# A change to a kernel

A Trainium2 kernel in Tile. Each change is traced through the code before it is run; then its result is given, and at the end why.

## The inputs

From the reference program:

~~~python
D_MODEL = 1024
BATCH = 1
SEQ = 1024
DEPTH = 1
FOX_HEADS = 8
FOX_HEAD_DIM = 64
FOX_WIDTH = FOX_HEADS * FOX_HEAD_DIM
Q_BLOCK = 128
FORGET_BIAS_INIT = 5.0
GMLP_GROUPS = 8
GMLP_GROUP_DIM = 64
GMLP_WIDTH = GMLP_GROUPS * GMLP_GROUP_DIM
GMLP_CHUNK = 128
N_EXPERTS = 32
TOP_K = 4
D_FF = D_MODEL
SWIGLU_LIMIT = 7.0
SWIGLU_ALPHA = 1.702
MOE_BLOCK = 128
PLE_DIM = 256
LN_EPS = 1e-5
DEEPNORM_ALPHA = (2.0 * DEPTH) ** 0.25
DEEPNORM_BETA = (8.0 * DEPTH) ** -0.25
OFF_Q = 0
OFF_K = OFF_Q + FOX_WIDTH
OFF_V = OFF_K + FOX_WIDTH
OFF_F = OFF_V + FOX_WIDTH
OFF_U = OFF_F + FOX_HEADS
OFF_GV = OFF_U + GMLP_WIDTH
OFF_GA = OFF_GV + GMLP_WIDTH
OFF_GB = OFF_GA + D_MODEL
D_IN_PROJ = OFF_GB + D_MODEL
SPLIT_POINTS = (OFF_K, OFF_V, OFF_F, OFF_U, OFF_GV, OFF_GA, OFF_GB)
kernel_name = 'hybrid_fox_gmlp_moe_block'
_first_inputs = setup_inputs
_narrow_inputs = setup_inputs
~~~

The reference program's inputs, by name, type and shape:

~~~text
x: float32 [1, 1024, 1024]
p: float32 [1, 1, 1024, 256]
w_in: float32 [1, 1024, 4616]
b_in: float32 [1, 4616]
gmlp_ln_g: float32 [1, 512]
gmlp_ln_b: float32 [1, 512]
w_spatial: float32 [1, 8, 128, 128]
b_spatial: float32 [1, 8, 128]
w_branch_a: float32 [1, 512, 1024]
w_branch_b: float32 [1, 512, 1024]
w_out: float32 [1, 1024, 1024]
b_out: float32 [1, 1024]
ln1_g: float32 [1, 1024]
ln1_b: float32 [1, 1024]
w_router: float32 [1, 1024, 32]
b_router: float32 [1, 32]
w_gate_up: float32 [1, 32, 1024, 2048]
b_gate_up: float32 [1, 32, 2048]
w_down: float32 [1, 32, 1024, 1024]
b_down: float32 [1, 32, 1024]
ln2_g: float32 [1, 1024]
ln2_b: float32 [1, 1024]
w_ple: float32 [1, 256, 1024]
w_ple_gate: float32 [1, 1024, 1024]
b_ple_gate: float32 [1, 1024]
ln3_g: float32 [1, 1024]
ln3_b: float32 [1, 1024]
~~~

## The kernel

This version passes the check below. Parts that the changes do not touch are left out, as marked.

~~~python
import math
from contextlib import ExitStack
import concourse.bass as bass
import concourse.tile as tile
from concourse import mybir
from concourse.bass import ds
from concourse._compat import with_exitstack
FT = mybir.dt.float32
F16 = mybir.dt.float16
BF = mybir.dt.bfloat16
I32 = mybir.dt.int32
U32 = mybir.dt.uint32
AF = mybir.ActivationFunctionType
OP = mybir.AluOpType
AX = mybir.AxisListType
ET = mybir.EngineType
P = 128
T = 1024
D = 1024
NB = T // P
KB = D // P
E = 32
H = 8
WS = 256.0
ALPHA = 2.0 ** 0.25
SEL = 64.0
EPS = 1e-5
OFF_V, OFF_U, OFF_GV, OFF_GA, OFF_GB = 1024, 1544, 2056, 2568, 3592
WIN = [256, 232, 208, 192, 180, 176, 168, 164, 160, 156, 150, 144, 138, 134, 130, 128,
       128, 128, 126, 124, 124, 120, 118, 114, 110, 108, 104, 102, 100, 98, 92, 88]
ORDER = [0, 16, 20, 17, 6, 15, 19, 3, 28, 25, 29, 1, 30, 22, 8, 21, 9, 27, 31, 10, 26, 7, 11, 23, 2, 24, 4, 13, 18, 14,
         5, 12]
N_T8, N_T4, N_T2 = 15, 16, 4
class Pipe:
    def __init__(self):
# ... lines 36 to 41 stand in the diff
            f(*args)
    def drain(self):
        while self.q:
            self.tick()
class K:
# ... lines 47 to 51 left out
        self.ps = pool("ps", space=bass.MemoryType.PSUM)
    def t8(self, shape, dtype, name):
        return self.arena.tile(shape, dtype, tag="t8", name=name, bufs=N_T8)
    def t4(self, shape, dtype, name):
        return self.arena.tile(shape, dtype, tag="t4", name=name, bufs=N_T4)
    def t2(self, shape, dtype, name):
        return self.arena.tile(shape, dtype, tag="t2", name=name, bufs=N_T2)
    def small(self, shape, dtype, name, bufs=2):
        return self.const.tile(shape, dtype, tag=name, name=name, bufs=bufs)
    def bank(self, shape=None):
        return self.ps.tile(shape or [P, 512], FT, tag="bank", name="bank", bufs=8)
    def row(self, t, src):
        self.nc.gpsimd.dma_start(t, bass.AP(tensor=src.tensor, offset=src.offset, ap=[[0, P], [1, t.shape[-1]]]))
    def split(self, hi, lo, src, scale):
        nc = self.nc
        nc.scalar.activation(hi, src, AF.Copy, scale=scale)
        nc.vector.scalar_tensor_tensor(lo, src, scale, hi, op0=OP.mult, op1=OP.subtract)
    def stage(self, parts, cols=256, st=None):
        st = st or (self.t4 if cols <= 128 else self.t8)([P, KB, cols], FT, "stage")
        for sl, src in parts:
            self.nc.sync.dma_start(st[(slice(None), *sl) if isinstance(sl, tuple) else (slice(None), sl)], src)
        return st
    def unit(self, st, cols=256, u=None):
# ... lines 75 to 95 stand in the diff
    def norm(self, x, n, g, b, eps=EPS):
        nc = self.nc
        mean, (y, c) = self.moments(x, n, eps)
        r = self.small([P, 1], FT, "nr", 4)
        nc.vector.tensor_scalar(r, y, c, None, op0=OP.mult)
        nc.vector.scalar_tensor_tensor(x, x, mean, g, op0=OP.subtract, op1=OP.mult)
        nc.vector.scalar_tensor_tensor(x, x, r, b, op0=OP.mult, op1=OP.add)
    def dump(self, name, ap):
        if self.dbg and name in self.dbg:
            self.nc.sync.dma_start(self.dbg[name], ap)
def consts(k):
# ... lines 107 to 121 left out
    k.sel = c.tile([P, P], F16, name="sel")
# ... lines 123 to 129 left out
def w_in_unit(k, c0, cols=256):
    w = k.a["w_in"]
    return k.stage([(slice(0, KB), w[0, :, c0:c0 + cols].rearrange("(k p) c -> p k c", p=P))], cols)
def three(nc, ps, n, lhs, rhs):
    for b in range(n):
        (lh, ll), (rh, rl) = lhs(b), rhs(b)
# ... lines 136 to 141 stand in the diff
    tc, nc, a = k.tc, k.nc, k.a
    b_in = a["b_in"][0]
    x = a["x"][0]
    xT = [[k.t8([P, 4, T], F16, "xT") for _ in range(2)] for _ in range(2)]
    xt = lambda sl: lambda b: tuple(xT[s][b // 4][:, b % 4, sl] for s in range(2))
# ... lines 147 to 150 left out
    def put_x(i):
        for h in range(2):
            pt = k.bank()
# ... lines 154 to 161 left out
    st = [w_in_unit(k, OFF_V, 260)]
# ... lines 163 to 168 left out
    rows = k.t2([32, P], FT, "rows")
# ... lines 170 to 174 left out
    units = {}
# ... lines 176 to 196 left out
        def fin():
            k.split(vh[:, i], vl[:, i], vf[:, :512], 1.0)
            nc.vector.tensor_scalar(f[:, i], vf[:, 512:520], 1.0 / WS, None, op0=OP.mult)
        p.at(1, fin)
    st = []
# ... lines 202 to 233 left out
    QS = 8.0 * WS * WS
    w8 = k.t2([P, 4, NB, H], FT, "w8")
    w8 = [w8[:, j] for j in range(4)]
    cd = tc.dram_tile([H, T], FT, name="c_dram")
# ... lines 238 to 249 left out
    def c2():
# ... lines 251 to 262 left out
        cN = k.t4([H, T], FT, "cN")
        nc.vector.tensor_scalar(cN, cT, -QS, None, op0=OP.mult)
        nc.sync.dma_start(cd, cN)
    p.at(2, c1)
    p.at(5, c2)
# ... lines 268 to 281 stand in the diff
                hs = slice(64 * h, 64 * h + 64)
                for r in range(2):
                    rs = slice(64 * r, 64 * r + 64)
                    if which == 0:
                        nc.sync.dma_start(s[0][rs, h, sl], tmp[hs, r])
# ... lines 287 to 294 stand in the diff
        for g in range(8):
            nc.vector.tensor_tensor(wsp[:, g], wsp[:, g], k.trilm, op=OP.mult)
        def t():
            for h in range(2):
                pt = k.bank()
                for j in range(4):
                    nc.tensor.transpose(pt[:, j * P:(j + 1) * P], wsp[:, 4 * h + j], k.identf)
# ... lines 302 to 310 stand in the diff
                st.append(qk_stage(1))
        else:
            spatial_weights()
    ug, vg, sg = {}, {}, {}
    def g_half(i, which):
# ... lines 316 to 318 left out
        ps = k.bank()
        for s in range(2):
            three(nc, ps[:, 256 * s:256 * s + 256], KB, xt(tok(i)), pair(units[("g0", "g1", "u0", "u1")[2 * which + s]]))
        dst, b = (vg[i], bg) if which == 0 else (ug[i], bu)
        def fin():
            nc.vector.scalar_tensor_tensor(dst, ps, 1.0 / WS, b, op0=OP.mult, op1=OP.add)
            nc.scalar.activation(dst, dst, AF.Gelu_apprx_tanh)
# ... lines 326 to 334 left out
        ps = k.bank()
# ... lines 336 to 339 left out
        def fin():
            nc.vector.scalar_tensor_tensor(
                s.rearrange("p (g d) -> p g d", g=8), ps.rearrange("p (g d) -> p g d", g=8),
                1.0 / (4.0 * WS), bsp[:, :, None].to_broadcast([P, 8, 64]), op0=OP.mult, op1=OP.add)
            nc.vector.tensor_tensor(s, s, ug[i], op=OP.mult)
        p.at(1, fin)
        p.at(3, g_out, i, s)
    def g_out(i, s):
        pt = k.bank()
        for j in range(4):
            nc.tensor.transpose(pt[:, j * P:(j + 1) * P], s[:, j * P:(j + 1) * P], k.identf)
        pt = pt.rearrange("p (j t) -> p j t", j=4)
        p.at(1, lambda: k.split(sT[0][:, :, tok(i)], sT[1][:, :, tok(i)], pt, 1.0))
    for i in range(NB):
        for which in range(2):
            p.tick()
            g_half(i, which)
        if i == 1:
            units["qk", 1] = k.unit(st.pop(0))
            st.append(qk_stage(2))
    aT = [k.t8([P, 4, T], F16, "aT") for _ in range(2)]
# ... lines 361 to 369 stand in the diff
        s = stacks[c]
        for b in range(0, n, 512):
            w = min(512, n - b)
            ps = k.bank()
            diag = b + w == n
            qs = s[0][:, hh, i * P:(i + 1) * P]
            nc.tensor.matmul(ps[:, :w], qs, s[1][:, hh, b:b + w], start=True, stop=False)
            if diag:
# ... lines 378 to 390 stand in the diff
            nb = min(4, i + 1 - b0)
# ... lines 392 to 399 stand in the diff
        if c not in att:
            att[c] = k.t4([P, NB, P], FT, "att")
        ps = k.bank()[:, :64]
        sl = slice(h * 64, (h + 1) * 64)
        three(nc, ps, i + 1, pair(pT), lambda b: (vh[:, b, sl], vl[:, b, sl]))
# ... lines 405 to 408 left out
    def a_out(c, q):
        for h in range(2):
            pt = k.bank()
            for j in range(4):
                nc.tensor.transpose(pt[:, j * P:(j + 1) * P], att[c][:, 4 * h + j], k.identf)
# ... lines 414 to 422 stand in the diff
            items += [(2 * c, NB - 1 - j), (2 * c + 1, j)]
        last.add(items[-1])
    q = Pipe()
    tga, early = {}, []
    fill = []
    for n, it in enumerate(items):
# ... lines 429 to 434 left out
        if r == 2 and c < 2:
# ... lines 436 to 438 left out
            else:
                st.append(w_in_unit(k, OFF_GA))
        if r == 2 and c == 2:
            tg = k.t8([P, 2, T], FT, "tga")
            gu = k.unit(st.pop(0))
# ... lines 444 to 455 stand in the diff
        c0 = P * j
        out = []
        if j >= 2:
            out.append(w_in_unit(k, OFF_GA + c0, P))
        out.append(w_in_unit(k, OFF_GB + c0, P))
        out.append(k.stage([(slice(4 * n, 4 * n + 4), w[:, c0:c0 + P].rearrange("(k p) c -> p k c", p=P))
                            for n, w in enumerate((wa, wb))], P))
        return out
    def merge(j, half, tgs, pss):
        for n in range(2):
            nc.vector.scalar_tensor_tensor(tgs[n], tgs[n], 1.0, pss[n], op0=OP.add, op1=OP.mult)
# ... lines 467 to 509 stand in the diff
    k.ple = k.tc.dram_tile([T, D], FT, name="ple_dram")
    box = {}
    def load():
        st = k.t8([P, KB, 256], FT, "stage")
        nc.sync.dma_start(st.rearrange("p (k a) c -> p k (a c)", k=2), a["w_ple"][0].rearrange("(k p) c -> p k c", p=P))
        box["st"] = st
        st = k.t8([P, KB, 256], FT, "stage")
        nc.sync.dma_start(st, a["p"][0, 0].rearrange("(i p) c -> p i c", p=P))
        box["p"] = st
    def prep():
        box["u"] = k.unit(box.pop("st")).rearrange("p s (k a) c -> p s k (a c)", k=2)
        box["pT"] = k.t8([P, 2, 2, T], F16, "pT")
    def turn(i):
        pt = k.bank()
        for j in range(4):
            nc.tensor.transpose(pt[:, j * P:(j + 1) * P], box["p"][:, i + j // 2, (j % 2) * P:(j % 2 + 1) * P], k.identf)
        pt = pt.rearrange("p (i k t) -> p k i t", i=2, k=2)
        sl = slice(i * P, (i + 2) * P)
        hi, lo = (box["pT"][:, s, :, sl].rearrange("p k (i t) -> p k i t", i=2) for s in range(2))
        def fin():
# ... lines 530 to 544 stand in the diff
    nc = k.nc
    t = k.t2([P, D], F16, name)
    r = k.t4([1, D], FT, "brow")
    s = 1024.0 / SEL
    nc.gpsimd.dma_start(r, src)
    nc.gpsimd.memset(t, 0.0)
    nc.scalar.activation(t[0:1], r, AF.Copy, scale=s)
    nc.vector.scalar_tensor_tensor(t[32:33], r, s, t[0:1], op0=OP.mult, op1=OP.subtract)
    return t
def w_out_stage(k, n):
    return k.stage([(slice(0, KB), k.a["w_out"][0][:, 256 * n:256 * n + 256].rearrange("(k p) c -> p k c", p=P))])
def mid(k, mT, uo, windows, p):
# ... lines 557 to 560 left out
    bout = row_halves(k, a["b_out"], "bout")
# ... lines 562 to 572 left out
    nc.scalar.activation(bds, bd, AF.Copy, scale=16.0)
# ... lines 574 to 583 left out
    ones = c.tile([P, P], F16, name="ones")
    nc.vector.memset(ones, 1.0)
    tris = c.tile([P, P], F16, name="tris")
# ... lines 587 to 589 left out
    for q, (r, _) in enumerate(windows):
# ... lines 591 to 604 left out
    def load(i):
        h1[i] = k.t4([P, D], FT, "h1")
        nc.sync.dma_start(h1[i], a["x"][0, i * P:(i + 1) * P, :])
# ... lines 608 to 621 stand in the diff
            if n2:
# ... lines 623 to 629 stand in the diff
            pt = k.bank()
            for j in range(4):
                b = 4 * h + j
                nc.tensor.transpose(pt[:, j * P:(j + 1) * P], h1[i][:, b * P:(b + 1) * P], k.identf)
            o, s = t[:, 4 * h:4 * h + 4], pt.rearrange("p (j t) -> p j t", j=4)
            if h:
                nc.vector.tensor_copy(o, s)
            else:
                nc.scalar.activation(o, s, AF.Copy)
        p.at(1, logits, i, t)
    def logits(i, t):
        ps = k.bank()
        for b in range(KB):
# ... lines 643 to 649 stand in the diff
        nc.vector.max(top, lo)
        nc.vector.max_index(idx, top, lo)
        g4, idf, w = k.small([P, 4], FT, "g4"), k.small([P, 4], FT, "idf"), k.small([P, 2], FT, "gw")
# ... lines 653 to 663 left out
    def gates(i):
        pg = k.bank()
        nc.tensor.transpose(pg[:E, :P], G[:, i], k.identf)
        sl = slice(i * P, (i + 1) * P)
        def fin():
            nc.scalar.activation(gst[0:32, sl], pg[:E, :P], AF.Copy, scale=GS)
            nc.scalar.activation(gst[64:96, sl], pg[:E, :P], AF.Copy, scale=GS)
            nc.vector.scalar_tensor_tensor(gst[32:64, sl], pg[:E, :P], GS, gst[0:32, sl], op0=OP.mult, op1=OP.subtract)
        p.at(1, fin)
        p.at(2, fill.append, lambda: start(i))
# ... lines 674 to 681 left out
    bgu = [k.t4([E, D], FT, "bgu") for _ in range(2)]
    for h in range(2):
        nc.gpsimd.dma_start(bgu[h], a["b_gate_up"][0, :, h * D:(h + 1) * D])
    fill = []
# ... lines 686 to 688 left out
    for i in range(NB):
        for n2 in range(2):
            p.tick()
            mix(i, n2)
            if i + 2 < NB and n2:
                load(i + 2)
            if (i, n2) == (0, 1):
                pl_load()
            if (i, n2) == (2, 1):
# ... lines 698 to 711 stand in the diff
    step()
    pcn = k.bank()
    for b in range(NB):
        nc.tensor.matmul(pcn[:E, :E], ones[:, :E], gm[:, b], start=b == 0, stop=b == NB - 1)
    for b in range(NB):
        nc.tensor.matmul(pcn[:E, E:E + 1], gm[:, b], ones[:, 0:1], start=b == 0, stop=b == NB - 1)
    key, kcol, cnt = c.tile([E, E], FT, name="key"), c.tile([E, 2], FT, name="kcol"), c.tile([E, 2], FT, name="cnt")
    nc.vector.scalar_tensor_tensor(key, pcn[:E, :E], 32.0, iota[:E], op0=OP.mult, op1=OP.subtract)
# ... lines 720 to 727 stand in the diff
    nc.vector.tensor_copy(perm2[E:], perm)
    step()
    po = k.bank()
    nc.tensor.matmul(po[:1, :E], iotap[:E], perm, start=True, stop=True)
# ... lines 732 to 741 left out
        nc.tensor.matmul(prv[:, b], gst[0:64, b * P:(b + 1) * P], perm2, start=True, stop=True)
    k.place = c.tile([P, NB, E], FT, name="place")
# ... lines 744 to 753 stand in the diff
    for b in range(NB):
        for b2 in range(b):
            nc.tensor.matmul(ppv[:, b], ones, mr[:, b2], start=b2 == 0, stop=False)
        nc.tensor.matmul(ppv[:, b], tris, mr[:, b], start=b == 0, stop=True)
# ... lines 758 to 770 stand in the diff
    tc, nc, c = k.tc, k.nc, k.const
    wrow = c.tile([1, E], FT, name="wrow")
    for r, w in enumerate(windows):
# ... lines 774 to 789 stand in the diff
    nc.vector.tensor_scalar(num2, k.iota1[:E, :NB], ps[:E, 4:5], None, op0=OP.add)
    nc.vector.tensor_tensor(num2, num2, act, op=OP.mult)
    oh = k.t4([E, NB, N_OVER], F16, "ohv")
    nc.vector.tensor_tensor(oh, k.iota1[:E, None, :N_OVER].to_broadcast([E, NB, N_OVER]),
                            num2[:, :, None].to_broadcast([E, NB, N_OVER]), op=OP.is_equal)
    vals = c.tile([E, NB, 4], F16, name="ovals")
    nc.vector.memset(vals, 0.0)
# ... lines 797 to 805 stand in the diff
    k.over_f = tc.dram_tile([N_OVER, 4], FT, name="over_f_dram")
    k.over_i = tc.dram_tile([N_OVER, 4], I32, name="over_i_dram")
# ... lines 808 to 810 left out
def moe(k, windows, rest):
# ... lines 812 to 815 left out
    R = len(windows)
    windows = {q: w for q, (_, w) in enumerate(windows)}
# ... lines 818 to 820 left out
    def expert(r):
        if r not in reg:
# ... lines 823 to 828 stand in the diff
    seq = []
    for r in range(R + 1):
        if r < R:
            for u in range(4):
# ... lines 833 to 850 stand in the diff
        return [(w0, min(P, windows[r] - w0)) for w0 in range(0, windows[r], P)]
    idx, gate, xg, xgT, hT, ys = {}, {}, {}, {}, {}, {}
    def onehot(r, place):
        W = windows[r]
# ... lines 855 to 893 left out
        pt = k.bank()
# ... lines 895 to 897 left out
        src = pt.rearrange("p (j t) -> p j t", j=4)[:, :, :n]
        hi, lo = (t[:, s, 4 * h:4 * h + 4, w0:w0 + n] for s in range(2))
        def fin():
            nc.scalar.activation(hi, src, AF.Copy, scale=16.0)
            nc.vector.scalar_tensor_tensor(lo, src, 16.0, hi, op0=OP.mult, op1=OP.subtract)
        p.at(1, fin)
    def s1(kind, r, u, p):
        W = windows[r]
        un, x = units.pop((kind, r, u)), xgT[r]
        ps = k.bank([P, 2, 256])
# ... lines 908 to 915 left out
    zs = {}
    def take(kind, r, u, ps, p):
        W = windows[r]
# ... lines 919 to 922 left out
        for c in range(2):
            nc.scalar.activation(z[:, k0 + c], ps[:, c, :W], AF.Identity,
                                 bias=bias_of(r, 2 * u + c + 4 * k0), scale=1.0 / (16.0 * WS))
        g, up = z[:, 0:2], z[:, 2:4]
        if kind == "g":
# ... lines 928 to 934 stand in the diff
        def glu1():
            nc.scalar.activation(s, g, AF.Sigmoid, scale=1.702)
            nc.vector.tensor_scalar(up, up, 7.0, -7.0, op0=OP.min, op1=OP.max)
            nc.vector.scalar_tensor_tensor(up, up, 1.0, g, op0=OP.add, op1=OP.mult)
# ... lines 939 to 948 left out
        sl = slice(half * 512, half * 512 + 512)
# ... lines 950 to 959 left out
    def s2(r, u, p):
        W = windows[r]
# ... lines 962 to 976 left out
        ps = k.bank([P, 2, 256])
        for c in range(2):
            o = ps[:, c, :W]
            for b in range(KB):
                wh, wl = (un[:, s, b, c * P:(c + 1) * P] for s in range(2))
# ... lines 982 to 985 left out
        def back():
            for w0, n in win(r):
                if u % 2 == 0:
                    yps[r, w0] = k.bank()
                pt = yps[r, w0]
                for c in range(2):
                    o = (2 * (u % 2) + c) * P
                    nc.tensor.transpose(pt[:n, o:o + P], yt[:, c, w0:w0 + n], k.identf)
                if u % 2:
# ... lines 995 to 1020 stand in the diff
                find(r + 3, pipe)
        else:
            s1(kind, r, u, pipe)
            if r == 0 and (kind, u) == ("g", 0):
                find(2, pipe)
            if u >= 2 and r + 1 < R:
                i = 2 * (u - 2) + (kind == "u")
                ws = win(r + 1)
# ... lines 1029 to 1035 stand in the diff
        ti, tf = k.small([1, 4], I32, "over_i", 1), k.small([P, 4], FT, "over_f", 1)
        nc.sync.dma_start(ti, k.over_i[ds(it, 1), :])
        nc.sync.dma_start(tf, k.over_f[ds(it, 1), :].to_broadcast([P, 4]))
        e = nc.values_load(ti[0:1, 0:1], engines=[ET.SP], min_val=0, max_val=E - 1)
        sel = k.small([P, E], FT, "over_s", 1)
# ... lines 1041 to 1049 left out
        for h in range(2, 4):
            half = k.small([P, NB], FT, "over_h", 1)
# ... lines 1052 to 1054 left out
        choose(k.obias, k.bias, 16)
        p = Pipe()
        oh = onehot(OVER, lambda b: place[:, b:b + 1])
        gather(OVER, pick(OVER, oh, lambda b: val[:, b]))
# ... lines 1059 to 1064 stand in the diff
            units[kind, OVER, u] = k.unit(weights(kind, e, u, st[m % 2]), 256, un[m % 2])
            if kind == "d":
                p.drain()
                s2(OVER, u, p)
            else:
                s1(kind, OVER, u, p)
                p.tick()
        p.drain()
# ... lines 1073 to 1095 stand in the diff
        pt = k.bank()
        for j in range(4):
            b = 4 * h + j
            nc.tensor.transpose(pt[:, j * P:(j + 1) * P], h2[i][:, b * P:(b + 1) * P], k.identf)
        pt = pt.rearrange("p (j t) -> p j t", j=4)
        k.split(hs[i][:, 0, 4 * h:4 * h + 4], hs[i][:, 1, 4 * h:4 * h + 4], pt, 4.0)
    def gate(i, n2):
        if n2 == 0:
            zs[i] = k.t4([P, D], FT, "zg")
# ... lines 1105 to 1145 stand in the diff
    k = K(ctx, tc, a, out, dbg)
    windows = [(r, (windows or WIN)[r]) for r in ORDER]
    p = Pipe()
    mT, uo = pre(k, p)
    if phases > 1:
        rest = mid(k, mT, uo, windows, p)
    if phases > 2:
        us = moe(k, windows, rest)
# ... lines 1154 to 1163 left out
    arrays, args = {}, {}
# ... lines 1165 to 1167 left out
        args[name] = nc.dram_tensor(f"in_{name}_dram", arr.shape, mybir.dt.from_np(arr.dtype), kind="ExternalInput").ap()
# ... lines 1169 to 1173 left out
~~~

## The check

Each version is built for the chip and then run in the instruction-level simulator with its race detector on. The run must end, and the outputs must be finite and agree with the reference within bounds. A version can fail by a data race, a semaphore race, a deadlock, NaN or inf, wrong values, a read of memory that it has not written, or a refusal by the build. The simulator fills memory that was never written with NaN and refuses most reads of bytes that still belong to an earlier tile. Tile gives a tile its slot at its first write; tiles of one tag take their slots in the order in which the code first writes them, while other ready work may be reordered; a deadlock over slots is found when the kernel is built. The race detector takes semaphore waits and drains, with what follows from them, as order. Queue order serves between TensorE's matmuls and transposes, except in the row-tile case below; on another engine it does not order a compute instruction's write after an earlier compute instruction's read, whatever the distance. It also counts as data races, when nothing orders them, two engines on one PSUM bank and 32-partition quadrant, reads included; two matmuls from different row tiles of one tiling mode into one bank and quadrant; and two Pool instructions in which different Q7 cores both read or both write the same 16 partitions, the cores being counted from each operand's start partition. A wait on an engine's compute instruction covers its earlier compute instructions. Most reads of SBUF or PSUM bytes last written under another tensor's name are refused, padding included.

## Change 1, to the kernel above

~~~diff
--- before.py
+++ after.py
@@ -36,6 +36,8 @@
         self.n, self.q = 0, {}
     def at(self, delay, f, *args):
         self.q.setdefault(self.n + delay, []).append((f, args))
+    def first(self, delay, f, *args):
+        self.q.setdefault(self.n + delay, []).insert(0, (f, args))
     def tick(self):
         self.n += 1
         for f, args in self.q.pop(self.n, []):
@@ -75,21 +77,23 @@
         u = u or (self.t4 if cols <= 128 else self.t8)([P, 2, KB, cols], F16, "unit")
         self.split(u[:, 0], u[:, 1], st, WS)
         return u
-    def rsqrt(self, v):
-        nc = self.nc
-        b, t, y = (self.small([P, 1], d, n, 4) for d, n in ((I32, "rs_b"), (FT, "rs_t"), (FT, "rs_y")))
-        nc.vector.tensor_scalar(b, v.bitcast(I32), 1, None, op0=OP.logical_shift_right)
-        nc.vector.tensor_scalar(y.bitcast(I32), b, -1.0, 1597463007.0, op0=OP.mult, op1=OP.add)
+    def rsqrt(self, v, eng=None):
+        eng = eng or self.nc.vector
+        b, t, y = (self.small([P, 1], d, n, 2) for d, n in ((I32, "rs_b"), (FT, "rs_t"), (FT, "rs_y")))
+        self.nc.vector.tensor_scalar(b, v.bitcast(I32), 1, None, op0=OP.logical_shift_right)
+        self.nc.vector.tensor_scalar(y.bitcast(I32), b, -1.0, 1597463007.0, op0=OP.mult, op1=OP.add)
         for c in (3.0, 12.0, 768.0):
-            nc.vector.tensor_scalar(t, y, y, v, op0=OP.mult, op1=OP.mult)
-            nc.vector.scalar_tensor_tensor(y, t, c, y, op0=OP.subtract, op1=OP.mult)
+            eng.tensor_scalar(t, y, y, v, op0=OP.mult, op1=OP.mult)
+            eng.tensor_scalar(y, t, c, y, op0=OP.subtract, op1=OP.mult)
         return y, -1.0 / 8192.0
-    def moments(self, x, n, eps=EPS):
+    def moments(self, x, n, eps=EPS, s=None):
         nc = self.nc
         k = n // 512
-        s, m, v = (self.small(sh, FT, nm) for sh, nm in (([P, 2, 6], "bn_s"), ([P, 2], "bn_m"), ([P, 1], "bn_v")))
-        for i in range(k):
-            nc.vector.bn_stats(s[:, i], x[:, i * 512:(i + 1) * 512])
+        m, v = (self.small(sh, FT, nm) for sh, nm in (([P, 2], "bn_m"), ([P, 1], "bn_v")))
+        if not s:
+            s = self.small([P, 2, 6], FT, "bn_s")
+            for i in range(k):
+                nc.vector.bn_stats(s[:, i], x[:, i * 512:(i + 1) * 512])
         nc.vector.bn_aggr(m, s[:, :k])
         nc.vector.tensor_scalar(v, m[:, 1:2], eps, None, op0=OP.add)
         return m[:, 0:1], self.rsqrt(v)
@@ -136,6 +140,19 @@
         nc.tensor.matmul(ps, lh, rh, start=b == 0, stop=False)
         nc.tensor.matmul(ps, lh, rl, start=False, stop=False)
         nc.tensor.matmul(ps, ll, rh, start=False, stop=b == n - 1)
+def pieces(nc, bank, n, lhs, rhs, fin):
+    box = []
+    def part(b0):
+        if not b0:
+            box.append(bank())
+        for b in range(b0, b0 + 2):
+            (lh, ll), (rh, rl) = lhs(b), rhs(b)
+            nc.tensor.matmul(box[0], lh, rh, start=b == 0, stop=False)
+            nc.tensor.matmul(box[0], lh, rl, start=False, stop=False)
+            nc.tensor.matmul(box[0], ll, rh, start=False, stop=b == n - 1)
+        if b0 + 2 == n:
+            fin(box[0])
+    return [lambda b0=b0: part(b0) for b0 in range(0, n, 2)]
 def pair(t, *sl):
     return lambda b: tuple(t[(slice(None), s, b, *sl)] for s in range(2))
 def pre(k, p):
@@ -268,14 +285,12 @@
     stacks = {}
     def qk_group(c, which, half):
         sl = slice(half * 512, half * 512 + 512)
-        ps = k.bank()
-        three(nc, ps, KB, pair(units["qk", c], slice(which * P, which * P + P)), xt(sl))
         bias = bqk[:, 4 * which + c:4 * which + c + 1]
-        tmp = k.t2([P, 2, 512], F16, "qk_tmp")
-        if half == 0 and which == 0:
-            stacks[c] = [k.t4([P, 2, T], F16, "stack") for _ in range(3)]
-        s = stacks[c]
-        def fin():
+        def fin(ps):
+            tmp = k.t2([P, 2, 512], F16, "qk_tmp")
+            if half == 0 and which == 0:
+                stacks[c] = [k.t4([P, 2, T], F16, "stack") for _ in range(3)]
+            s = stacks[c]
             nc.scalar.activation(tmp[:, 0], ps, AF.Identity, bias=bias)
             nc.vector.scalar_tensor_tensor(tmp[:, 1], ps, bias, tmp[:, 0], op0=OP.add, op1=OP.subtract)
             for h in range(2):
@@ -287,8 +302,9 @@
                     else:
                         for v in range(2):
                             nc.sync.dma_start(s[1 + v][rs, h, sl], tmp[hs, v])
-        p.at(1, fin)
-    qk_groups = lambda c: [lambda w=w, hf=hf: qk_group(c, w, hf) for w in range(2) for hf in range(2)]
+        return pieces(nc, k.bank, KB, pair(units["qk", c], slice(which * P, which * P + P)), xt(sl),
+                      lambda ps: p.at(1, fin, ps))
+    qk_groups = lambda c: [g for w in range(2) for hf in range(2) for g in qk_group(c, w, hf)]
     sT = [k.t8([P, 4, T], F16, "sT") for _ in range(2)]
     wspT = k.t4([P, 2, 8, P], F16, "wspT")
     def spatial_weights():
@@ -302,9 +318,10 @@
                 pt = pt.rearrange("p (j t) -> p j t", j=4)
                 k.split(wspT[:, 0, 4 * h:4 * h + 4], wspT[:, 1, 4 * h:4 * h + 4], pt, WS)
         p.at(1, t)
-    for n, g in enumerate(qk_groups(0)):
+    for n in range(4):
         p.tick()
-        g()
+        for g in qk_group(0, *divmod(n, 2)):
+            g()
         if n < 3:
             units[("g1", "u0", "u1")[n]] = k.unit(st.pop(0))
             if n == 1:
@@ -361,9 +378,10 @@
     crow, att = {}, {}
     def a_qk(h, i, q):
         c, hh = divmod(h, 2)
-        if h not in crow:
-            crow[h] = k.t4([P, T], FT, "crow")
-            nc.sync.dma_start(crow[h], cd[h:h + 1, :].to_broadcast([P, T]))
+        if c not in crow:
+            crow[c] = k.t8([P, 2, T], FT, "crow")
+            for j in range(2):
+                nc.sync.dma_start(crow[c][:, j], cd[2 * c + j:2 * c + j + 1, :].to_broadcast([P, T]))
         n = (i + 1) * P
         lg = k.t4([P, T], FT, "lg")
         mx, sm = k.small([P, 2], FT, "mx", 4), k.small([P, 2], FT, "sm", 8)
@@ -378,13 +396,13 @@
                 nc.tensor.matmul(ps[:, w - P:w], k.identb, k.causal, start=False, stop=False)
             nc.tensor.matmul(ps[:, :w], qs, s[2][:, hh, b:b + w], start=False, stop=True)
             nc.vector.tensor_tensor_reduce(
-                out=lg[:, b:b + w], in0=ps[:, :w], in1=crow[h][:, b:b + w], scale=-1.0 / QS,
+                out=lg[:, b:b + w], in0=ps[:, :w], in1=crow[c][:, hh, b:b + w], scale=-1.0 / QS,
                 scalar=mx[:, 0:1] if b else 3e38, op0=OP.add, op1=OP.min,
                 accum_out=mx[:, 1:2] if b else mx[:, 0:1])
         m = mx[:, 1:2] if n > 512 else mx[:, 0:1]
-        nc.scalar.activation(lg[:, :n], lg[:, :n], AF.Exp, bias=m, scale=-1.0, accum_out=sm[:, 0:1])
-        q.at(1, lambda: nc.vector.reciprocal(sm[:, 1:2], sm[:, 0:1]))
-        q.at(2, a_tr, h, i, lg, sm[:, 1:2], q)
+        q.at(1, lambda: nc.scalar.activation(lg[:, :n], lg[:, :n], AF.Exp, bias=m, scale=-1.0, accum_out=sm[:, 0:1]))
+        q.at(2, lambda: nc.vector.reciprocal(sm[:, 1:2], sm[:, 0:1]))
+        q.at(3, a_tr, h, i, lg, sm[:, 1:2], q)
     def a_tr(h, i, lg, rinv, q):
         pT = k.t4([P, 2, NB, P], F16, "pT")
         for b0 in range(0, i + 1, 4):
@@ -392,8 +410,10 @@
             pt = k.bank()
             for j in range(nb):
                 nc.tensor.transpose(pt[:, j * P:(j + 1) * P], lg[:, (b0 + j) * P:(b0 + j + 1) * P], k.identf)
-            pt = pt.rearrange("p (j t) -> p j t", j=4)
-            k.split(pT[:, 0, b0:b0 + nb], pT[:, 1, b0:b0 + nb], pt[:, :nb], WS)
+            pt = pt.rearrange("p (j t) -> p j t", j=4)[:, :nb]
+            hi, lo = (pT[:, s, b0:b0 + nb] for s in range(2))
+            nc.scalar.activation(hi, pt, AF.Copy, scale=WS)
+            q.at(1, nc.vector.scalar_tensor_tensor, lo, pt, WS, hi, OP.mult, OP.subtract)
         q.at(2, a_pv, h, i, pT, rinv, q)
     def a_pv(h, i, pT, rinv, q):
         c, hh = divmod(h, 2)
@@ -414,9 +434,10 @@
             sl = slice(h * 512, (h + 1) * 512)
             q.at(1, k.split, aT[0][:, c, sl], aT[1][:, c, sl], pt.rearrange("p (j t) -> p j t", j=4), 16.0)
     def gate_group(u, o, j, g, half, dst):
-        ps = k.bank()
-        three(nc, ps, KB, pair(u, slice(o, o + P)), xt(slice(half * 512, half * 512 + 512)))
-        p.at(1, lambda: nc.scalar.activation(dst, ps, AF.Tanh, bias=bgate[:, 8 * g + j:8 * g + j + 1], scale=0.5 / WS))
+        def fin(ps):
+            nc.scalar.activation(dst, ps, AF.Tanh, bias=bgate[:, 8 * g + j:8 * g + j + 1], scale=0.5 / WS)
+        return pieces(nc, k.bank, KB, pair(u, slice(o, o + P)), xt(slice(half * 512, half * 512 + 512)),
+                      lambda ps: p.at(1, fin, ps))
     items, last = [], set()
     for c in range(4):
         for j in range(NB):
@@ -444,12 +465,13 @@
             for j in range(2):
                 for half in range(2):
                     tga[j, half] = tg[:, j, half * 512:half * 512 + 512]
-                    early.append(lambda j=j, half=half: gate_group(gu, j * P, j, 0, half, tga[j, half]))
+                    early += gate_group(gu, j * P, j, 0, half, tga[j, half])
         q.tick()
         p.tick()
         a_qk(*it, q)
-        if r % 4 == 1 and fill:
-            fill.pop(0)()
+        for _ in range(2 if r < 3 else 1):
+            if fill:
+                fill.pop(0)()
     mT = [[k.t8([P, 4, T], F16, "mT") for _ in range(2)] for _ in range(2)]
     wa, wb = a["w_branch_a"][0], a["w_branch_b"][0]
     def branch_stage(j):
@@ -467,43 +489,58 @@
         nc.vector.scalar_tensor_tensor(tgs[0], tgs[0], 1.0 / 16, tgs[1], op0=OP.mult, op1=OP.add)
         sl = slice(half * 512, half * 512 + 512)
         k.split(mT[0][j // 4][:, j % 4, sl], mT[1][j // 4][:, j % 4, sl], tgs[0], 4.0 / 512)
+    wo = {0: w_out_stage(k, 0)}
     uo = []
-    wo = [w_out_stage(k, 0)]
+    def w_out(n):
+        uo.append(k.unit(wo.pop(n)))
+        if n < 3:
+            wo[n + 1] = w_out_stage(k, n + 1)
     sts = {0: branch_stage(0)}
     us = {0: [k.unit(s, P) for s in sts.pop(0)]}
     sts[1] = branch_stage(1)
-    for n in range(6):
-        q.tick()
-    for j in range(KB):
-        for half in range(2):
-            sl = slice(half * 512, half * 512 + 512)
-            u = us[j]
-            tgs = [tga[j, half] if j < 2 else k.t2([P, 512], FT, "tg"), k.t2([P, 512], FT, "tg")]
+    tgs = {}
+    def gates(j, half):
+        if j < 2:
+            tgs[j, half] = [tga[j, half], k.t4([P, 512], FT, "tg")]
+        else:
+            t = k.t4([P, 2, 512], FT, "tg")
+            tgs[j, half] = [t[:, 0], t[:, 1]]
+            for g in gate_group(us[j][-3], 0, j, 0, half, tgs[j, half][0]):
+                g()
             p.tick()
             q.tick()
-            if j >= 2:
-                gate_group(u[-3], 0, j, 0, half, tgs[0])
-                p.tick()
-                q.tick()
-            gate_group(u[-2], 0, j, 1, half, tgs[1])
+        for g in gate_group(us[j][-2], 0, j, 1, half, tgs[j, half][1]):
+            g()
+    def branches(j, half):
+        sl = slice(half * 512, half * 512 + 512)
+        pss = []
+        for src, b0 in ((aT, 0), (sT, 4)):
+            pss.append(k.bank())
+            three(nc, pss[-1], 4, lambda b: pair(us[j][-1])(b0 + b), lambda b: (src[0][:, b, sl], src[1][:, b, sl]))
+        p.at(1, merge, j, half, tgs.pop((j, half)), pss)
+    for j in range(KB + 1):
+        for half in range(2):
             p.tick()
             q.tick()
-            if half == 0 and j + 1 < KB:
-                us[j + 1] = [k.unit(s, P) for s in sts.pop(j + 1)]
-                if j + 2 < KB:
-                    sts[j + 2] = branch_stage(j + 2)
-            pss = []
-            for src, b0 in ((aT, 0), (sT, 4)):
-                pss.append(k.bank())
-                three(nc, pss[-1], 4, lambda b: pair(u[-1])(b0 + b), lambda b: (src[0][:, b, sl], src[1][:, b, sl]))
-            p.at(1, merge, j, half, tgs, pss)
-        del us[j]
-        if j == 2:
-            uo.append(k.unit(wo.pop()))
-            wo.append(w_out_stage(k, 1))
-    uo.append(k.unit(wo.pop()))
-    wo = [w_out_stage(k, n) for n in (2, 3)]
-    uo += [k.unit(s) for s in wo]
+            if j < KB:
+                gates(j, half)
+            if half == 0:
+                if j + 1 < KB:
+                    us[j + 1] = [k.unit(s, P) for s in sts.pop(j + 1)]
+                    if j + 2 < KB:
+                        sts[j + 2] = branch_stage(j + 2)
+                elif j == KB:
+                    w_out(3)
+            elif j in (4, 5, 7):
+                w_out(len(uo))
+            p.tick()
+            q.tick()
+            if j == 1:
+                q.drain()
+            if j:
+                branches(j - 1, half)
+        us.pop(j - 1, None)
+    p.tick()
     return mT, uo
 def ple_proj(k, p):
     nc, a = k.nc, k.a
@@ -530,15 +567,19 @@
             for kk in range(2):
                 k.split(hi[:, kk], lo[:, kk], pt[:, kk], 16.0)
         p.at(1, fin)
-    def tile_(i):
+    def tile_(i, h):
         u = box["u"]
-        o = k.t4([P, D], FT, "ple")
-        for h in range(2):
-            ps = k.bank()
-            three(nc, ps, 2, pair(box["pT"], slice(i * P, (i + 1) * P)), pair(u, slice(h * 512, h * 512 + 512)))
+        if h == 0:
+            box[i] = k.t4([P, D], FT, "ple")
+        o = box[i]
+        ps = k.bank()
+        three(nc, ps, 2, pair(box["pT"], slice(i * P, (i + 1) * P)), pair(u, slice(h * 512, h * 512 + 512)))
+        def fin():
             nc.scalar.activation(o[:, h * 512:(h + 1) * 512], ps, AF.Copy, scale=1.0 / (16.0 * WS))
-        nc.gpsimd.dma_start(k.ple[i * P:(i + 1) * P, :], o)
-    return load, prep, [lambda i=i: turn(i) for i in range(0, NB, 2)], [lambda i=i: tile_(i) for i in range(NB)]
+            if h:
+                nc.gpsimd.dma_start(k.ple[i * P:(i + 1) * P, :], box.pop(i))
+        p.at(1, fin)
+    return load, prep, [lambda i=i: turn(i) for i in range(0, NB, 2)], [lambda i=i, h=h: tile_(i, h) for i in range(NB) for h in range(2)]
 GS = 2.0 ** 14
 AS = 16.0 * GS
 def row_halves(k, src, name):
@@ -608,14 +649,14 @@
     def mix(i, n2):
         ps = k.bank()
         sl = slice(n2 * 512, n2 * 512 + 512)
-        nc.tensor.matmul(ps, k.sel, bout[:, sl], start=True, stop=False)
         for n in range(2):
             o = ps[:, n * 256:(n + 1) * 256]
             for b in range(KB):
                 (mh, ml), (wh, wl) = (mT[s][b // 4][:, b % 4, i * P:(i + 1) * P] for s in range(2)), pair(uo[2 * n2 + n])(b)
-                nc.tensor.matmul(o, mh, wh, start=False, stop=False)
+                nc.tensor.matmul(o, mh, wh, start=b == 0, stop=False)
                 nc.tensor.matmul(o, mh, wl, start=False, stop=False)
-                nc.tensor.matmul(o, ml, wh, start=False, stop=n == 1 and b == KB - 1)
+                nc.tensor.matmul(o, ml, wh, start=False, stop=False)
+            nc.tensor.matmul(o, k.sel, bout[:, n2 * 512 + n * 256:n2 * 512 + n * 256 + 256], start=False, stop=True)
         x = h1[i][:, sl]
         def fin():
             nc.vector.scalar_tensor_tensor(x, x, ALPHA * 4.0 * WS, ps, op0=OP.mult, op1=OP.add)
@@ -623,7 +664,7 @@
                 k.norm(h1[i], D, g1, b1, EPS * (4.0 * WS) ** 2)
                 nc.sync.dma_start(k.h1d[i * P:(i + 1) * P, :], h1[i])
                 p.at(2, turn, i)
-        p.at(1, fin)
+        (p.at if i + 1 < NB else p.first)(1, fin)
     def turn(i):
         t = k.t4([P, KB, P], FT, "h1T")
         for h in range(2):
@@ -643,7 +684,7 @@
             nc.tensor.matmul(ps[:, :E], t[:, b], wr[:, b], start=b == 0, stop=b == KB - 1)
         p.at(1, choose, i, ps)
     def choose(i, ps):
-        lo = k.small([P, E], FT, "lo")
+        lo = k.small([P, E], FT, "lo", 1)
         nc.vector.tensor_tensor(lo, ps[:, :E], br, op=OP.add)
         k.dump(f"lo{i}", lo)
         top, idx = k.small([P, 8], FT, "top"), k.small([P, 8], U32, "idx")
@@ -698,14 +739,15 @@
                 pl_prep()
                 fill += pl_turns
                 fill += pl_tiles
-            if n2 == 0 and fill and i < 7:
+            if fill and i < 7:
                 fill.pop(0)()
     def step(n=1):
+        p.tick()
         for _ in range(n):
-            p.tick()
             if fill:
                 fill.pop(0)()
-    step(5)
+    for n in (3, 2, 1, 1, 1):
+        step(n)
     k.dump("G", G)
     gm = k.small([P, NB, E], F16, "gm", 1)
     nc.vector.tensor_scalar(gm, G, 0.0, None, op0=OP.is_gt)
@@ -720,8 +762,8 @@
     nc.vector.scalar_tensor_tensor(kcol[:, 0:1], pcn[:E, E:E + 1], 32.0, iotap[:E], op0=OP.mult, op1=OP.subtract)
     nc.vector.tensor_copy(cnt[:, 0:1], pcn[:E, E:E + 1])
     nc.vector.tensor_copy(cnt[:, 1:2], iotap[:E])
-    gt, rank = c.tile([E, E], FT, name="gt"), c.tile([E, 1], FT, name="rank")
-    nc.vector.tensor_scalar(gt, key, kcol[:, 0:1], None, op0=OP.is_gt, op1=OP.add, accum_out=rank)
+    rank = c.tile([E, 1], FT, name="rank")
+    nc.vector.tensor_scalar(key, key, kcol[:, 0:1], None, op0=OP.is_gt, op1=OP.add, accum_out=rank)
     perm, perm2 = c.tile([E, E], FT, name="perm"), c.tile([64, E], F16, name="perm2")
     nc.vector.tensor_scalar(perm, qrank, rank, None, op0=OP.is_equal)
     nc.vector.tensor_copy(perm2[:E], perm)
@@ -744,10 +786,6 @@
     mr = k.small([P, NB, E], F16, "gm", 1)
     nc.vector.tensor_scalar(mr, prv, 0.0, None, op0=OP.is_gt)
     k.split(k.val[:, :, 2], k.val[:, :, 3], prv, 1.0)
-    pb = k.bank()
-    for n in range(16):
-        nc.tensor.matmul(pb[:, n * E:(n + 1) * E], bgu[n // 8][:, (n % 8) * P:(n % 8 + 1) * P], perm,
-                         start=True, stop=True)
     step()
     pp = k.bank()
     ppv = pp[:, :NB * E].rearrange("p (b e) -> p b e", b=NB)
@@ -758,13 +796,16 @@
     nc.vector.scalar_tensor_tensor(k.place, ppv, 1.0, mr, op0=OP.add, op1=OP.mult)
     k.dump("place", k.place)
     k.bias = c.tile([P, 16, E], FT, name="bias")
-    nc.scalar.activation(k.bias, pb.rearrange("p (n e) -> p n e", n=16), AF.Copy)
-    k.dump("bias", k.bias)
     def rest():
-        while fill:
+        pb = k.bank()
+        for n in range(16):
+            nc.tensor.matmul(pb[:, n * E:(n + 1) * E], bgu[n // 8][:, (n % 8) * P:(n % 8 + 1) * P], perm,
+                             start=True, stop=True)
+        nc.scalar.activation(k.bias, pb.rearrange("p (n e) -> p n e", n=16), AF.Copy)
+        k.dump("bias", k.bias)
+        for _ in range(3):
             step()
-        p.drain()
-        overflow(k, [w for _, w in windows], ones, tris)
+        return step, p, overflow(k, [w for _, w in windows], ones, tris)
     return rest
 N_OVER = 64
 def overflow(k, windows, ones, tris):
@@ -774,16 +815,20 @@
         nc.gpsimd.memset(wrow[:, r:r + 1], float(w))
     one = c.tile([1, 1], FT, name="one")
     nc.vector.memset(one, 1.0)
+    yield
     ps = k.bank()
     nc.tensor.matmul(ps[:E, 0:1], wrow, one, start=True, stop=True)
+    yield
     first = c.tile([E, NB], FT, name="first")
     nc.gpsimd.iota(first, pattern=[[P, NB]], base=0, channel_multiplier=0, allow_small_or_imprecise_dtypes=True)
     nc.vector.tensor_scalar(first, first, ps[:E, 0:1], None, op0=OP.add)
     act, num, n16 = c.tile([E, NB], FT, name="act"), c.tile([E, 1], FT, name="num"), c.tile([E, 1], F16, name="n16")
     nc.vector.tensor_scalar(act, first, k.rcnt[:, 0:1], None, op0=OP.is_lt, op1=OP.add, accum_out=num)
     nc.vector.tensor_copy(n16, num)
+    yield
     nc.tensor.matmul(ps[:E, 4:5], tris[:E, :E], n16, start=True, stop=True)
     nc.tensor.matmul(ps[:1, 8:9], n16, ones[:E, 0:1], start=True, stop=True)
+    yield
     k.n_over = c.tile([1, 1], I32, name="n_over")
     nc.vector.tensor_copy(k.n_over, ps[:1, 8:9])
     num2 = c.tile([E, NB], FT, name="num2")
@@ -797,9 +842,11 @@
     nc.vector.tensor_copy(vals[:, :, 0], k.rcnt[:, 1:2].to_broadcast([E, NB]))
     nc.vector.tensor_copy(vals[:, :, 1], k.iotap[:E].to_broadcast([E, NB]))
     nc.vector.tensor_copy(vals[:, :, 2], first)
+    yield
     po = k.bank()
     for j in range(NB):
         nc.tensor.matmul(po[:N_OVER, :4], oh[:, j], vals[:, j], start=j == 0, stop=j == NB - 1)
+    yield
     tf, ti = c.tile([N_OVER, 4], FT, name="otf"), c.tile([N_OVER, 4], I32, name="oti")
     nc.vector.tensor_copy(tf, po[:N_OVER, :4])
     nc.vector.tensor_copy(ti, po[:N_OVER, :4])
@@ -823,6 +870,8 @@
             reg[r] = nc.values_load(k.order[0:1, r:r + 1], engines=[ET.SP], min_val=0, max_val=E - 1)
         return reg[r]
     def weights(kind, e, u, st=None):
+        if kind == "w":
+            return k.stage([(slice(0, KB), a["w_ple_gate"][0][:, 256 * u:256 * u + 256].rearrange("(k p) c -> p k c", p=P))])
         c0 = 256 * u + (D if kind == "u" else 0)
         w = (wdn if kind == "d" else wgu)[ds(e, 1), :, c0:c0 + 256]
         return k.stage([(slice(0, KB), w.rearrange("o (k p) c -> p (o k) c", p=P))], 256, st)
@@ -833,18 +882,23 @@
                 seq += [("g", r, u), ("u", r, u)]
         if r:
             seq += [("d", r - 1, u) for u in range(4)]
+    loads = seq + [("w", R, u) for u in range(4)]
     staged, units = {}, {}
-    def stage(n):
-        if n < len(seq):
-            kind, r, u = seq[n]
-            staged[n] = weights(kind, expert(r), u)
+    def stage(n, wait=False):
+        if n < len(loads):
+            kind, r, u = loads[n]
+            st = None
+            if wait:
+                st = k.t8([P, KB, 256], FT, "stage")
+                nc.gpsimd.memset(st[0:1, 0, 0:1], 0.0)
+            staged[n] = weights(kind, expert(r) if r < R else None, u, st)
     def high(n):
-        if n < len(seq):
-            units[seq[n]] = k.t8([P, 2, KB, 256], F16, "unit")
-            nc.scalar.activation(units[seq[n]][:, 0], staged[n], AF.Copy, scale=WS)
+        if n < len(loads):
+            units[loads[n]] = k.t8([P, 2, KB, 256], F16, "unit")
+            nc.scalar.activation(units[loads[n]][:, 0], staged[n], AF.Copy, scale=WS)
     def low(n):
-        if 0 <= n < len(seq):
-            u = units[seq[n]]
+        if 0 <= n < len(loads):
+            u = units[loads[n]]
             nc.vector.scalar_tensor_tensor(u[:, 1], staged.pop(n), WS, u[:, 0], op0=OP.mult, op1=OP.subtract)
             stage(n + N_AHEAD)
     def win(r):
@@ -928,7 +982,7 @@
             p.at(1, lambda: nc.vector.tensor_scalar(g, g, 7.0, None, op0=OP.min))
             return
         del zs[r, u]
-        s = k.t2([P, 2, 256], FT, "sig")[:, :, :W]
+        s = (k.osig if r == OVER else k.t2([P, 2, 256], FT, "sig"))[:, :, :W]
         if u == 0:
             hT[r] = k.t8([P, 2, KB, 256], F16, "hT")
         hi, lo = (hT[r][:, i, 2 * u:2 * u + 2, :W] for i in range(2))
@@ -995,26 +1049,40 @@
                     p.at(1, put, r, w0, n, u // 2, pt)
         p.at(1, lambda: nc.scalar.activation(yt[:, :, :W], ps[:, :, :W], AF.Copy))
         p.at(3, back)
-    for n in range(N_AHEAD):
+    for n in range(2):
         stage(n)
     find(0, pipe)
     for _ in range(4):
         pipe.tick()
+    for n in range(2, N_AHEAD):
+        stage(n, True)
     find(1, pipe)
+    for n in range(2):
+        high(n)
+        low(n)
+    step, p, over = rest()
     for _ in range(4):
         pipe.tick()
-    rest()
-    for n in range(LEAD):
-        high(n)
-        low(n - 1)
     for h in range(2):
         for w0, n in win(0):
             turn(0, w0, n, h, pipe)
             pipe.tick()
+    for n in range(2, LEAD):
+        high(n)
+        low(n)
     for n, (kind, r, u) in enumerate(seq):
         pipe.tick()
         high(n + LEAD)
-        low(n + LEAD - 1)
+        if n:
+            low(n + LEAD - 1)
+        if n < 12:
+            step()
+        if n == 12:
+            p.drain()
+        if n >= 30:
+            next(over, None)
+        if n == len(seq) - 3:
+            post_rows(k)
         if kind == "d":
             s2(r, u, pipe)
             if u == 0:
@@ -1029,7 +1097,8 @@
                 if i % 2 < len(ws):
                     turn(r + 1, *ws[i % 2], i // 2, pipe)
     pipe.drain()
-    us = [post_unit(k, n) for n in range(4)]
+    low(len(seq) + LEAD - 1)
+    us = [units.pop(("w", R, u)) for u in range(4)]
     windows[OVER] = P
     n = nc.values_load(k.n_over[0:1, 0:1], min_val=0, max_val=N_OVER)
     with tc.For_i(0, n, 1) as it:
@@ -1059,6 +1128,7 @@
         for h in range(2):
             turn(OVER, 0, P, h, p)
             p.tick()
+        k.osig = k.t2([P, 2, 256], FT, "sig")
         st = [k.t8([P, KB, 256], FT, "stage") for _ in range(2)]
         un = [k.t8([P, 2, KB, 256], F16, "unit") for _ in range(2)]
         for m, (kind, u) in enumerate([(x, u) for u in range(4) for x in "gu"] + [("d", u) for u in range(4)]):
@@ -1073,23 +1143,40 @@
     return us
 LEAD, N_AHEAD = 4, 6
 OVER = "over"
-def post_unit(k, n):
-    w = k.a["w_ple_gate"][0]
-    return k.unit(k.stage([(slice(0, KB), w[:, 256 * n:256 * n + 256].rearrange("(k p) c -> p k c", p=P))]))
+def post_rows(k):
+    k.bg = row_halves(k, k.a["b_ple_gate"], "bg")
+    k.rows = {}
+    for n in ("ln2_g", "ln2_b", "ln3_g", "ln3_b"):
+        k.rows[n] = k.t4([P, D], FT, n)
+        k.row(k.rows[n], k.a[n][0])
 def post(k, us, p):
-    nc, a = k.nc, k.a
-    bg = row_halves(k, a["b_ple_gate"], "bg")
-    rows = {}
-    for n in ("ln2_g", "ln2_b", "ln3_g", "ln3_b"):
-        rows[n] = k.t4([P, D], FT, n)
-        k.row(rows[n], a[n][0])
+    nc, rows = k.nc, k.rows
     h2, hs, pl, zs = {}, {}, {}, {}
+    col = lambda name: k.small([P, 1], FT, name, 2)
     def load(i):
-        h2[i], pl[i] = k.t4([P, D], FT, "h2"), k.t4([P, D], FT, "pl")
+        h2[i] = k.t4([P, D], FT, "h2")
         nc.sync.dma_start(h2[i], k.acc[i * P:(i + 1) * P, :])
+    def load_p(i):
+        pl[i] = k.t4([P, D], FT, "pl")
         nc.sync.dma_start(pl[i], k.ple[i * P:(i + 1) * P, :])
-    def first(i):
-        k.norm(h2[i], D, rows["ln2_g"], rows["ln2_b"], EPS * AS * AS)
+    def stats(x, scale, n):
+        s, m, q, v = (col(f"{c}_{n}") for c in "smqv")
+        w = k.t2([P, D], F16, "junk")
+        nc.scalar.activation(w, x, AF.Copy, scale=1.0 / scale, accum_out=s)
+        yield
+        nc.vector.tensor_scalar(m, s, -scale / D, None, op0=OP.mult)
+        nc.scalar.activation(w, x, AF.Square, bias=m, accum_out=q)
+        yield
+        nc.vector.tensor_scalar(v, q, 1.0 / D, EPS * scale * scale, op0=OP.mult, op1=OP.add)
+        y, c = k.rsqrt(v, nc.gpsimd)
+        yield
+        apply(x, n, m, (y, c))
+    def apply(x, n, m, r):
+        y, c = r
+        nc.vector.scalar_tensor_tensor(x, x, m, rows[n + "_g"], op0=OP.add, op1=OP.mult)
+        t = k.small([P, 1], FT, "nr", 4)
+        nc.vector.tensor_scalar(t, y, c, None, op0=OP.mult)
+        nc.vector.scalar_tensor_tensor(x, x, t, rows[n + "_b"], op0=OP.mult, op1=OP.add)
     def turn(i, h):
         if h == 0:
             hs[i] = k.t4([P, 2, KB, P], F16, "h2T")
@@ -1105,41 +1192,68 @@
         z, t = zs[i], hs[i]
         ps = k.bank()
         sl = slice(n2 * 512, n2 * 512 + 512)
-        nc.tensor.matmul(ps, k.sel, bg[:, sl], start=True, stop=False)
         for n in range(2):
             o = ps[:, n * 256:(n + 1) * 256]
             for b in range(KB):
                 (hh, hl), (wh, wl) = (t[:, s, b] for s in range(2)), pair(us[2 * n2 + n])(b)
-                nc.tensor.matmul(o, hh, wh, start=False, stop=False)
+                nc.tensor.matmul(o, hh, wh, start=b == 0, stop=False)
                 nc.tensor.matmul(o, hh, wl, start=False, stop=False)
-                nc.tensor.matmul(o, hl, wh, start=False, stop=n == 1 and b == KB - 1)
+                nc.tensor.matmul(o, hl, wh, start=False, stop=False)
+            nc.tensor.matmul(o, k.sel, k.bg[:, n2 * 512 + n * 256:n2 * 512 + n * 256 + 256], start=False, stop=True)
         def fin():
             nc.scalar.activation(z[:, sl], ps, AF.Sigmoid, scale=1.0 / (4.0 * WS))
             nc.vector.tensor_tensor(z[:, sl], z[:, sl], pl[i][:, sl], op=OP.mult)
             nc.vector.scalar_tensor_tensor(z[:, sl], h2[i][:, sl], ALPHA, z[:, sl], op0=OP.mult, op1=OP.add)
+            if i == NB - 1:
+                nc.vector.bn_stats(end[:, n2], z[:, sl])
         p.at(1, fin)
-    def last(i):
-        k.norm(zs[i], D, rows["ln3_g"], rows["ln3_b"])
-        nc.sync.dma_start(k.out[0, i * P:(i + 1) * P, :], zs.pop(i))
-    for i in range(3):
-        load(i)
-    first(0)
+    def store(i):
+        nc.gpsimd.dma_start(k.out[0, i * P:(i + 1) * P, :], zs.pop(i))
+    end = k.small([P, 2, 6], FT, "end", 1)
+    load(0)
+    load(1)
+    load_p(0)
+    load(2)
+    for i in range(2):
+        k.norm(h2[i], D, rows["ln2_g"], rows["ln2_b"], EPS * AS * AS)
+        if i == 0:
+            for h in range(2):
+                turn(i, h)
+    run = []
+    def go(n=2):
+        for s in run[:n]:
+            next(s, None)
+    for i in range(NB):
+        go(1)
+        p.tick()
+        go()
+        if i > 1:
+            store(i - 2)
+        gate(i, 0)
+        if i + 1 < NB:
+            for h in range(2):
+                turn(i + 1, h)
+            load_p(i + 1)
+        run = ([stats(h2[i + 2], AS, "ln2")] if i + 2 < NB else []) + ([stats(zs[i - 1], 1.0, "ln3")] if i else [])
+        go()
+        go()
+        go()
+        p.tick()
+        gate(i, 1)
+        if i + 3 < NB:
+            load(i + 3)
+    go()
+    store(NB - 2)
+    p.tick()
+    z = zs.pop(NB - 1)
+    mean, (y, c) = k.moments(z, D, EPS, end)
+    r = k.small([P, 1], FT, "nr", 4)
+    nc.vector.tensor_scalar(r, y, c, None, op0=OP.mult)
     for h in range(2):
-        turn(0, h)
-    for i in range(NB):
-        for n2 in range(2):
-            p.tick()
-            gate(i, n2)
-            if i + 1 < NB:
-                if n2 == 0:
-                    first(i + 1)
-                    if i + 3 < NB:
-                        load(i + 3)
-                else:
-                    for h in range(2):
-                        turn(i + 1, h)
-        p.at(2, last, i)
-    p.drain()
+        sl = slice(512 * h, 512 * h + 512)
+        nc.vector.scalar_tensor_tensor(z[:, sl], z[:, sl], mean, rows["ln3_g"][:, sl], op0=OP.subtract, op1=OP.mult)
+        nc.vector.scalar_tensor_tensor(z[:, sl], z[:, sl], r, rows["ln3_b"][:, sl], op0=OP.mult, op1=OP.add)
+        nc.sync.dma_start(k.out[0, (NB - 1) * P:, sl], z[:, sl])
 @with_exitstack
 def block_kernel(ctx: ExitStack, tc: tile.TileContext, a: dict, out: bass.AP, dbg=None, phases=9, windows=None):
     ctx.enter_context(tc.manual_schedule())
~~~

### Trace

1. Inventory, in diff order.
 - `Pipe.first` inserts at the head of a tick.
 - `rsqrt` takes an engine; its tags `rs_*` go from 4 to 2 bufs. `moments` can take ready stats.
 - `pieces` cuts a 24-matmul group into four parts on one bank; it serves `qk_group` and `gate_group`.
 - `crow` moves from t4 to one t8 per pair of heads. Exp, reciprocal and `a_tr` move one tick later, and the low split in `a_tr` is deferred.
 - The branch loop is skewed by one `j`; `w_out` stages 2 and 3 and units 1 to 3 (t8) come earlier, and `tg` becomes t4.
 - `tile_` is halved; `mix` and `gate` put the bias matmul last.
 - `rest` returns `step, p`, and overflow is a generator. The `w` loads join the expert stream, with `osig` and `post_rows`.
 - `post` uses generator `stats` with an F16 `junk`, Pool Newton steps and a split tail.

2. `mix`: does `start=b == 0` on the second 256 columns damage the first? The Trainium skill (PSUM page) says `first_mm` clears the bits of the whole bank in the quadrants written, not the data. The n=0 half gets its 24 matmuls and its `k.sel` matmul before n=1 starts, so nothing is accumulated there later. The same holds in `gate`. Closed.

3. `pieces`: are the operands present when the list is built? `units["qk", c]` is now read at construction. Unit 1 is made at `i == 1` of the g loop. Later units come at r==2, a full c before their use. Parts are 4 groups x 4 = 16; pops over 16 items are 2+2+2+13 = 19. Enough.

4. Banks in attention. Within a q tick, the new `a_tr` comes before the old low splits. The `i` values run 7,0,6,1,5,2,4,3,3,4,..., so neighbours need 2+1 banks. At a c boundary it is 2+2. Boundary: 4 for `a_tr`, 2 for old and new `a_pv`, 1 piece = 7. Around `a_out`: 3+2+2+1 = 8 with 8 bufs. `a_qk` frees its banks in its own body. The tick of `a_out` is left out, but either plausible reading stays at 8.

5. t8 at c==2, r==2: xT 4, v 2, sT 2, aT 2, crow 1, qk unit 1, stage 1, gu 1 = 14, below `N_T8`. Branch loop at j=5: xT 4, sT 2, aT 2, mT 4, two units and one stage = 15. At j=7, half 1, `gates(7, 1)` has ended xT before `w_out(2)`, leaving 12. It fits.

6. Is aT complete when branches(0) reads it? `q.drain()` stands at j==1 before `branches(j - 1, half)`. The last `merge` runs in the final `p.tick()`. w_out(0), (1), (2), (3) fall at j=4, 5, 7, 8, each with its stage present. Closed.

7. t4 in attention: stacks 6, att 2, lg 3, pT 3 = 14 of 16, since crow left the tag. In the branch loop a conversion holds about 8, new stages bring 10, and the pending tg tiles about 3 more. It fits.

8. Does removing `while fill: step()` lose work? Pops after `fill += pl_tiles`: 9 in the mix loop, 3+2+1+1+1 = 8, at least 3 bare steps, 3 in `rest`, 12 in the expert loop = 35. Entries: 4 turns, 16 half tiles, 8 starts = 28. `p.drain()` comes at n==12, and the first down projection is at n=16. The ple entries go first, so their t8 tiles end before xgT[1] is needed.

9. Expert stream: `high(4)` runs at n=0, `low(4)` at n=1; the last `high` is len+3, and `low(len(seq)+LEAD-1)` closes it. Steady t8: units 5, stages 6, xgT 2, hT 2 = 15. The memset of one element in `stage(n, True)` is overwritten by the DMA on the same tile; Tile orders that. The `w` units are popped under the keys used to make them.

10. Overflow generator: `next` from n=30, seven sections, done by n=36, well before `values_load(k.n_over...)`. Its `ps` bank lasts four turns, at a time of one-window experts. Fine.

11. `post` order, i=0: `run` holds ln2 of 2. Three `go()` calls run copy, square and Newton; at i=1 `go(1)` applies it, before `turn(2)`. ln3 of i-1 is applied at i+1 before `store(i - 1)`. At i=7, `go(1)` applies ln3 of 5, then store(5); after the loop come ln3 of 6 and store(6). Two `rs_y` columns are live with 2 bufs. `k.rsqrt(v, nc.gpsimd)` touches SBUF columns on the same partitions only. Junk: 2 plus `bg` = 3 of 4 t2.

12. `post` values. `w = k.t2([P, D], F16, "junk")`. The first pass writes `AF.Copy, scale=1.0 / scale`; with scale = AS, values are of order 1. Then `m = s * (-scale / D)` is minus the mean in the units of x.

13. Second pass: `nc.scalar.activation(w, x, AF.Square, bias=m, accum_out=q)`. Which scale is x in? The same tile is normalised for i=0,1 with `EPS * AS * AS`, and here `EPS * scale * scale` is added, so x carries AS = 16 * 2^14 = 2^18 = 262144. No scale is given on this Square. For a deviation of 1 the output is 2^36 = 6.9e10; F16 ends at 65504. Anything deviating by more than 256/262144, about 0.001, overflows.

14. Does something keep the overflow harmless? `q` is an FT column, and the Trainium skill (activation tables page) says the accumulator adds the fp32 results, so the variance may survive: 1024 * 6.9e10 = 7e13 is finite. The elements stored to `junk` are still out of F16 range and become inf on conversion. Nobody reads `junk`, but the check also counts inf on the way. This is met on every row for i=2 to 7. For ln3, scale is 1.0 and squares stay small.

15. Tail: `moments(z, D, EPS, end)` has both stats written by the two `fin` calls for i == 7, the second in the `p.tick()` just before. Closed.

16. Weighing: slots come out exactly full but not over; orders and lifetimes close. The one certain numeric event is the unscaled Square into an F16 tile at 2^36. The forecast is inf on the way, with the remaining chance that an unread junk tile is not inspected or saturates.

Verdict before the run: it produces NaN or inf (chance of passing: 35 in 100).

### Result

The version passed the check.

## Why change 1 passed

A near version was refused by the build:

~~~text
ValueError: I-33225: Engine Pool is invalid for TensorScalarPtr instruction. Must be DVE. A scalar_tensor_tensor runs only on the Vector engine (DVE), and the compiler refuses the program. Use nc.vector.scalar_tensor_tensor
  line 1240, in post: go()
  line 1225, in go: next(s, None)
  line 1171, in stats: y, c = k.rsqrt(v, nc.gpsimd)
  line 87, in rsqrt: eng.scalar_tensor_tensor(y, t, c, y, op0=OP.subtract, op1=OP.mult)
~~~

From that version to this one:

~~~diff
--- before.py
+++ after.py
@@ -85,5 +85,5 @@
         for c in (3.0, 12.0, 768.0):
             eng.tensor_scalar(t, y, y, v, op0=OP.mult, op1=OP.mult)
-            eng.scalar_tensor_tensor(y, t, c, y, op0=OP.subtract, op1=OP.mult)
+            eng.tensor_scalar(y, t, c, y, op0=OP.subtract, op1=OP.mult)
         return y, -1.0 / 8192.0
     def moments(self, x, n, eps=EPS, s=None):
~~~

The easiest place to break was the Newton step of `rsqrt`, which `stats` now calls as `k.rsqrt(v, nc.gpsimd)`. The near version wrote `eng.scalar_tensor_tensor(y, t, c, y, ...)`. The build refused it with "Engine Pool is invalid for TensorScalarPtr instruction. Must be DVE", at that line.

This version writes `eng.tensor_scalar(y, t, c, y, op0=OP.subtract, op1=OP.mult)`. The arithmetic is unchanged. `y` is a `[P, 1]` column, so a per-partition scalar holds the same number as a tensor operand of one column, and both forms give (t - c) * y. The shift and the int32 step that form the first guess stay on `self.nc.vector`. All Pool operands are SBUF columns, so the PSUM ban is not touched. The rule about the engine comes from the message; the acceptance of `tensor_scalar` on Pool comes from this run.

The Square pass also holds. `w` is never read. Only the fp32 column `q` is used, and the Trainium skill's page on ScalarE activation tables says the accumulator adds the fp32 results. The estimated sum near 7e13 is finite. Whether the unread F16 elements become inf or saturate is not shown by any run output.

On a chip. No chip run of this version is shown, and a pass in the simulator leaves that open.

The trace in hindsight. Steps 14 and 16 went wrong. Step 13 is true as far as it goes and read the scale correctly: AS is 2^18, and the Square of a deviation of 1 is 2^36, beyond F16. Step 14 then assumed that an unread element of `junk` would fail the check. It had already written the facts that close it: `accum_out=q` is an FT column, the sum is finite, and nobody reads `w`. No printed line lets that tile reach an output. Step 16 nevertheless ranked this as a certain event. The passing version contains that Square, so the predicted failure did not follow.

Step 11 visited `k.rsqrt(v, nc.gpsimd)` but checked only memory and partitions. It never asked whether each instruction in the loop is allowed on Pool. It did not quote `eng.tensor_scalar(y, t, c, y, ...)`, although the diff shows the change away from `scalar_tensor_tensor` on that line. That was the place where the near version was refused.

To carry over. When a helper gains an engine argument, check every instruction it issues for legality on the new engine. For an overflowing scratch output, follow which result is read and whether it is the fp32 accumulator before forecasting inf.
